# A change to a kernel

A Trainium2 kernel in Tile for eight cores. Each change is traced through the code before it is run; then its result is given, and at the end why.

## The inputs

From the reference program:

~~~python
D_MODEL = 1024
BATCH = 1
SEQ = 512
DEPTH = 1
CHUNK = 64
HEAD_DIM = 64
D_MIX = D_MODEL
N_MIXERS = 4
D_GROUP = D_MIX // N_MIXERS
POOL_WINDOWS = (2, 4, 8, 16)
POOL_GROUPS = len(POOL_WINDOWS)
POOL_CH = D_GROUP // POOL_GROUPS
B_HEADS = D_GROUP // HEAD_DIM
B_LEFT_CHUNKS = 8
B_BAND = (B_LEFT_CHUNKS + 1) * CHUNK
REL_CLIP = 128
C_HEADS = D_GROUP // HEAD_DIM
C_KV_HEADS = 2
C_GRP = C_HEADS // C_KV_HEADS
C_WINDOW = 128
C_WIN_CHUNKS = C_WINDOW // CHUNK
C_BAND = C_WIN_CHUNKS * CHUNK
SGU_GROUPS = 4
SGU_CH = D_GROUP // SGU_GROUPS
SGU_LEN = 128
IN_WIDTHS = (D_GROUP,
             D_GROUP, D_GROUP, D_GROUP,
             C_HEADS * HEAD_DIM, C_KV_HEADS * HEAD_DIM, C_KV_HEADS * HEAD_DIM,
             D_GROUP, D_GROUP)
D_IN = sum(IN_WIDTHS)
IN_SPLITS = [int(s) for s in np.cumsum(IN_WIDTHS)[:-1]]
PEER_HEADS = 8
N_KEYS = 128
N_EXPERTS = N_KEYS * N_KEYS
PEER_TOPK = 16
D_QUERY = 256
D_SUBKEY = D_QUERY // 2
PEER_BLOCK = 128
LN_EPS = 1e-5
NEG = -1e30
def setup_float32(seed: int = 0) -> dict:
    key = jax.random.key(0)
    ks = jax.random.split(key, 24)
    nrm = lambda k, shape, s: jax.random.normal(k, shape, jnp.float32) * s
    L = DEPTH
    return {
        "x": nrm(ks[0], (BATCH, SEQ, D_MODEL), 1.0),
        "ln_in_g": 1.0 + nrm(ks[1], (D_MODEL,), 0.02),
        "ln_in_b": nrm(ks[2], (D_MODEL,), 0.02),
        "w_in": nrm(ks[3], (L, D_MODEL, D_IN), D_MODEL ** -0.5),
        "w_out": nrm(ks[4], (L, D_MIX, D_MODEL), D_MIX ** -0.5 * BETA),
        "pool_lin": nrm(ks[5], (L, POOL_GROUPS, POOL_CH, POOL_CH), POOL_CH ** -0.5),
        "pool_scale": 1.0 + nrm(ks[6], (L, D_GROUP), 0.1),
        "rel_bias": nrm(ks[7], (L, B_HEADS, 2 * REL_CLIP + 1), 0.3),
        "sinks": nrm(ks[8], (L, C_HEADS), 0.5),
        "sgu_ln_g": 1.0 + nrm(ks[9], (L, D_GROUP), 0.02),
        "sgu_ln_b": nrm(ks[10], (L, D_GROUP), 0.02),
        "sgu_w": nrm(ks[11], (L, SGU_GROUPS, SGU_LEN, SGU_LEN), SGU_LEN ** -0.5),
        "sgu_b": 1.0 + nrm(ks[12], (L, SGU_GROUPS, SGU_LEN), 0.01),
        "ln1_g": 1.0 + nrm(ks[13], (L, D_MODEL), 0.02),
        "ln1_b": nrm(ks[14], (L, D_MODEL), 0.02),
        "peer_wq": nrm(ks[15], (L, D_MODEL, PEER_HEADS * D_QUERY), D_MODEL ** -0.5),
        "peer_keys": nrm(ks[16], (L, PEER_HEADS, 2, N_KEYS, D_SUBKEY), D_SUBKEY ** -0.5),
        "expert_u": nrm(ks[17], (L, N_EXPERTS, D_MODEL), D_MODEL ** -0.5),
        "expert_v": nrm(ks[18], (L, N_EXPERTS, D_MODEL), BETA),
        "ln2_g": 1.0 + nrm(ks[19], (L, D_MODEL), 0.02),
        "ln2_b": nrm(ks[20], (L, D_MODEL), 0.02),
    }
def setup_float32(seed=0):
    import zlib
    import numpy as np
    out = dict(_drawn_inputs(seed))
    spreads = {}
    factors = {'sinks': 19.925,
     'sgu_ln_g': 16.424,
     'sgu_ln_b': 10.895,
     'sgu_b': 15.246,
     'ln2_g': 22.858,
     'ln2_b': 23.714,
     'rel_bias': 2.915}
    for name, (base, spread) in spreads.items():
        noise = np.random.default_rng([zlib.crc32(name.encode()), seed]).standard_normal(out[name].shape)
        drawn = base * np.exp(spread * noise) if base else spread * noise
        out[name] = __import__('jax').numpy.asarray(drawn.astype(out[name].dtype))
    for name, factor in factors.items():
        out[name] = (out[name] * factor).astype(out[name].dtype)
    return out
def setup_inputs():
    return {k: jnp.asarray(v).astype(jnp.bfloat16) for k, v in setup_float32(0).items()}
~~~

## The kernel

This version passes the check below.

~~~python
import numpy as np
import ml_dtypes
from contextlib import ExitStack
from concourse import mybir, bass
BF = mybir.dt.bfloat16
F32 = mybir.dt.float32
I32 = mybir.dt.int32
AF = mybir.ActivationFunctionType
OP = mybir.AluOpType
AX = mybir.AxisListType
GR = [list(range(8))]
ALPHA = 2.0 ** 0.25
EPS = 1e-5
NEG = -1e30
ALLC = ("core_a", "core_b", "hbm")
RECTS = ((0, 2, 16), (2, 2, 5), (4, 4, 3), (8, 8, 1))
def input_shard_spec():
    return {
        "peer_wq": (None, None, ALLC),
        "peer_keys": (None, ALLC, None, None, None),
        "expert_u": (None, ALLC, None),
        "expert_v": (None, ALLC, None),
    }
def _tables():
    band = np.zeros((8, 128, 4, 64), np.float32)
    alibi = np.zeros((8, 2, 64, 2, 128), np.float32)
    maskb = np.zeros((8, 128, 512), np.float32)
    sgum = np.zeros((8, 128, 128), np.float32)
    i = np.arange(64)
    for c in range(8):
        for g, w in enumerate((2, 4, 8, 16)):
            for t in range(64):
                tg = 64 * c + t
                n = min(tg + 1, w)
                for s in range(128):
                    sg = 64 * c - 64 + s
                    if sg >= 0 and tg - n < sg <= tg:
                        band[c, s, g, t] += 1.0 / n
                band[c, 64 + t, g, t] -= 1.0
        p = np.arange(128)
        dist = np.abs(64 + i[:, None] - p[None, :]).astype(np.float32)
        for b in range(2):
            for g in range(2):
                h = 2 * b + g
                al = -(2.0 ** (-8.0 * (h + 1.0) / 4)) * dist
                if c == 0:
                    al = np.where(p[None, :] < 64, NEG, al)
                alibi[c, g, :, b, :] = al
        maskb[c, :, 64 * (c + 1):] = NEG
        par = c % 2
        for t in range(64):
            if par:
                sgum[c, t, :64 + t + 1] = 1.0
            else:
                sgum[c, t, 64:64 + t + 1] = 1.0
    tab = np.concatenate([band.reshape(8, 128, 256), alibi.reshape(8, 128, 256), maskb, sgum], axis=2)
    ident = np.eye(128, dtype=np.float32)
    sel = np.zeros((128, 176), np.float32)
    for r in range(8):
        for t in range(16):
            sel[16 * r + t, 112 + t] = 1.0
    const = np.concatenate([ident, sel], axis=1)
    bf = ml_dtypes.bfloat16
    return tab.reshape(1024, 1152).astype(bf), const.astype(bf)
def kernel(tc, ins, outs):
    nc = tc.nc
    with tc.manual_schedule():
        _body(tc, nc, ins, outs)
def _body(tc, nc, ins, outs):
    V, S, P, T, D = nc.vector, nc.scalar, nc.gpsimd, nc.tensor, nc.sync
    tab_np, const_np = _tables()
    tab_d = nc.inline_tensor(tab_np, name="ptab")
    const_d = nc.inline_tensor(const_np, name="pconst")
    ext_d = nc.dram_tensor("extbias", [4, 1024], BF)
    apid = S.partition_id()
    pid = D.partition_id()
    par = pid % 2
    with ExitStack() as es:
        sb = es.enter_context(tc.sbuf_pool(name="sb", bufs=1))
        psA = es.enter_context(tc.psum_pool(name="psA", bufs=4))
        psB = es.enter_context(tc.psum_pool(name="psB", bufs=2))
        def ps1(dt=F32):
            return psA.tile([128, 512] if dt == F32 else [128, 1024], dt, name="ps1", tag="ps1")
        def ps2():
            return psB.tile([128, 1024], F32, name="ps2", tag="ps2")
        def t_(name, shape, dt=BF):
            return sb.tile(shape, dt, name=name)
        epool = tc.sbuf_pool(name="early", bufs=1)
        ep = epool.__enter__()
        def e_(name, shape, dt=BF):
            return ep.tile(shape, dt, name=name)
        def gb_(name, i):
            return sb.tile([128, 1024], BF, name=name, tag="gb%d" % i)
        bigA = t_("bigA", [128, 16, 1024])
        bigB = t_("bigB", [128, 16, 1024])
        UT = t_("UT", [128, 8, 2048])
        wo = sb.tile([128, 8, 1024], BF, name="wo", tag="wo")
        wq = t_("wq", [128, 8, 256])
        w = bigA[:].rearrange("p a b -> p (a b)").rearrange("p (k c) -> p k c", k=8)
        U = bigB
        Vx = bigA
        HW = bigB[:].rearrange("p a b -> p (a b)")
        H = HW[:, 0:8192].rearrange("p (i t) -> p i t", i=16)
        W = HW[:, 8192:16384].rearrange("p (i t) -> p i t", i=16)
        wrm = e_("wrm", [128, 512])
        V.memset(wrm[:], 0.0)
        vecs = e_("vecs", [128, 128])
        P.memset(vecs[:], 0.0)
        mhalf = t_("mhalf", [128, 1], F32)
        P.memset(mhalf[:], -0.5)
        xs = e_("xs", [128, 1024])
        S.dma_start(out=xs[64:128, :], in_=ins["x"][0, bass.ds(apid * 64, 64), :])
        S.dma_start(out=xs[0:64, :], in_=ins["x"][0, bass.ds(((apid + 7) % 8) * 64, 64), :])
        for r, n in ((0, "ln_in_g"), (8, "ln_in_b")):
            S.dma_start(out=vecs[r:r + 8, :], in_=ins[n].rearrange("(k p) -> k p", p=128))
        for r, n in ((16, "ln1_g"), (24, "ln1_b")):
            S.dma_start(out=vecs[r:r + 8, :], in_=ins[n][0].rearrange("(k p) -> k p", p=128))
        S.dma_start(out=vecs[32:34, :], in_=ins["pool_scale"][0].rearrange("(k p) -> k p", p=128))
        ext = e_("ext", [4, 1024])
        D.dma_start(out=ext[:, 383:640], in_=ins["rel_bias"][0])
        const = t_("const", [128, 304])
        D.dma_start(out=const[:], in_=const_d[:, :])
        ident = const[:, 0:128]
        w_in_v = ins["w_in"][0].rearrange("(k p) c -> p k c", p=128)
        def load_w(c0, c1):
            for kh in range(2):
                D.dma_start(out=w[:, 4 * kh:4 * kh + 4, c0:c1], in_=w_in_v[:, 4 * kh:4 * kh + 4, c0:c1])
        load_w(512, 1024)
        tab = e_("tab", [128, 1152])
        D.dma_start(out=tab[:], in_=tab_d[bass.ds(pid * 128, 128), :])
        band = tab[:, 0:256]
        alibi = tab[:, 256:512]
        maskb = tab[:, 512:1024]
        sgum = tab[:, 1024:1152]
        slng = e_("slng", [128, 256])
        slnb = e_("slnb", [128, 256])
        D.dma_start(out=slng[:], in_=ins["sgu_ln_g"][0].partition_broadcast(128))
        D.dma_start(out=slnb[:], in_=ins["sgu_ln_b"][0].partition_broadcast(128))
        load_w(1536, 2048)
        P.tensor_copy(ext[:, 0:383], ext[:, 383:384].to_broadcast([4, 383]))
        P.tensor_copy(ext[:, 640:1024], ext[:, 639:640].to_broadcast([4, 384]))
        D.dma_start(out=ext_d[:, :], in_=ext[:])
        wsl = e_("wsl", [128, 4, 128])
        V.memset(wsl[:], 0.0)
        D.dma_start(out=wsl[0:64, :, 0:64],
                    in_=ins["sgu_w"][0, :, bass.ds(par * 64, 64), 0:64].rearrange("g t s -> t g s"))
        D.dma_start(out=wsl[0:64, :, 64:128],
                    in_=ins["sgu_w"][0, :, bass.ds(par * 64, 64), bass.ds(par * 64, 64)].rearrange("g t s -> t g s"))
        sgb = e_("sgb", [128, 4, 64])
        V.memset(sgb[:], 0.0)
        D.dma_start(out=sgb[0:1, :, :],
                    in_=bass.AP(tensor=ins["sgu_b"], offset=par * 64, ap=[[512, 1], [128, 4], [1, 64]]))
        load_w(0, 512)
        toep = e_("toep", [128, 2, 512])
        for e in range(2):
            src = bass.AP(tensor=ext_d, offset=pid * 64 + 1024 * e, ap=[[1, 64], [2048, 2], [1, 512]])
            D.dma_start(out=toep[64 * e:64 * e + 64, :, :], in_=src)
        load_w(1024, 1536)
        sinkb = t_("sinkb", [128, 2])
        for g in range(2):
            src = bass.AP(tensor=ins["sinks"], offset=g, ap=[[0, 64], [2, 2]])
            D.dma_start(out=sinkb[64 * g:64 * g + 64, :], in_=src, allow_slow_non_contiguous=True)
        lin = e_("lin", [128, 2, 128])
        V.memset(lin[:], 0.0)
        for e in range(2):
            D.dma_start(out=lin[64 * e:64 * e + 64, :, 64 * e:64 * e + 64],
                        in_=ins["pool_lin"][0, e::2].rearrange("g c d -> c g d"))
        wo_v = ins["w_out"][0].rearrange("(k p) c -> p k c", p=128)
        for k0, k1 in ((0, 2), (4, 6), (6, 8), (2, 4)):
            D.dma_start(out=wo[:, k0:k1, :], in_=wo_v[:, k0:k1, :])
        gin = gb_("gin", 0)
        bin_ = gb_("bin_", 1)
        D.dma_start(out=gin[:], in_=ins["ln_in_g"][:].partition_broadcast(128))
        D.dma_start(out=bin_[:], in_=ins["ln_in_b"][:].partition_broadcast(128))
        wq_v = ins["peer_wq"][0].rearrange("(k p) c -> p k c", p=128)
        keys = t_("keys", [128, 2, 128])
        u_v = ins["expert_u"][0].rearrange("(i j) d -> j i d", j=128)
        for i in range(4):
            D.dma_start(out=U[:, 2 * i:2 * i + 2, :], in_=u_v[:, 2 * i:2 * i + 2, :])
        D.dma_start(out=wq[:], in_=wq_v)
        D.dma_start(out=keys[:], in_=ins["peer_keys"][0, 0].rearrange("z n d -> n z d"))
        for i in range(4, 8):
            D.dma_start(out=U[:, 2 * i:2 * i + 2, :], in_=u_v[:, 2 * i:2 * i + 2, :])
        v_v = ins["expert_v"][0].rearrange("(i j) d -> j i d", j=128)
        yT = e_("yT", [128, 10, 128])
        V.memset(yT[:], 0.0)
        ydf = e_("ydf", [128, 2, 64], F32)
        bq = e_("bq", [128, 2, 128])
        V.memset(bq[:], 0.0)
        cq = e_("cq", [128, 2, 128])
        V.memset(cq[:], 0.0)
        ones = t_("ones", [128, 128])
        V.memset(ones[:], 1.0)
        L = t_("L", [128, 4, 128])
        V.memset(L[:], 0.0)
        identf = t_("identf", [128, 128], F32)
        V.tensor_copy(identf[:], ident)
        identa = t_("identa", [128, 128], F32)
        V.tensor_scalar(identa[:], ident, ALPHA, None, op0=OP.mult)
        for i in range(22):
            wp = ps1()
            T.matmul(wp[:], wrm[:, 0:128], wrm[:], start=True, stop=True)
        vps = ps1(BF)
        T.transpose(vps[:, 0:128], vecs[:], ident)
        vecT = t_("vecT", [128, 128], F32)
        V.tensor_copy(vecT[:], vps[:, 0:128])
        cnt = [0]
        def ln_mv(src, n, sep=None):
            cnt[0] += 1
            q = cnt[0]
            m = (n + 511) // 512
            st = t_("st%d" % q, [128, m, 6], F32)
            mv = t_("mv%d" % q, [128, 2], F32)
            rs = t_("rs%d" % q, [128, 1], F32)
            for j in range(m):
                V.bn_stats(st[:, j, :], src[:, j * 512:min(n, j * 512 + 512)])
            V.bn_aggr(mv[:], st[:])
            V.tensor_scalar(rs[:], mv[:, 1:2], EPS, None, op0=OP.add)
            P.tensor_tensor(rs[:], rs[:], mhalf[:], op=OP.pow)
            return mv, rs
        mv, rs = ln_mv(xs, 1024)
        xh = e_("xh", [128, 1024], F32)
        xT = e_("xT", [128, 8, 128])
        xTf = e_("xTf", [128, 8, 128], F32)
        tps = []
        V.tensor_scalar(xh[:], xs[:], mv[:, 0:1], rs[:], op0=OP.subtract, op1=OP.mult)
        for hf in range(2):
            tp = ps1()
            for k in range(4 * hf, 4 * hf + 4):
                T.transpose(tp[:, 128 * (k % 4):128 * (k % 4) + 128], xh[:, 128 * k:128 * k + 128], identf[:])
            tps.append(tp)
        for k in range(4):
            V.tensor_scalar(xT[:, k, :], tps[0][:, 128 * k:128 * k + 128], vecT[:, k:k + 1], vecT[:, 8 + k:9 + k], op0=OP.mult, op1=OP.add)
        for k in range(4, 8):
            S.activation(xT[:, k, :], tps[1][:, 128 * (k - 4):128 * (k - 4) + 128], AF.Identity, bias=vecT[:, 8 + k:9 + k], scale=vecT[:, k:k + 1])
        def nat(p, c0, c1, xx=(0,)):
            n = len(xx) * 8
            for j, x_ in enumerate(xx):
                for k in range(8):
                    T.matmul(p, (xTl if x_ else xT)[:, k, :], w[:, k, c0:c1], start=(j + k == 0), stop=(8 * j + k == n - 1))
        def tra(out, lh, rh):
            for k in range(8):
                T.matmul(out, lh(k), rh(k), start=(k == 0), stop=(k == 7))
        own = lambda k: xT[:, k, 64:128]
        pay1 = e_("pay1", [128, 384])
        kp = ps1()
        for b in range(2):
            tra(kp[:, 64 * b:64 * b + 64], lambda k: w[:, k, 512 + 128 * b:640 + 128 * b], own)
        vp = ps1()
        nat(vp[:, 0:256], 768, 1024)
        S.copy(pay1[:, 0:128], kp[:, 0:128])
        V.tensor_copy(pay1[:, 128:384], vp[:, 0:256])
        ag1 = e_("ag1", [128, 8, 384])
        with tc.collective(replica_groups=GR, shared_outs=[ag1[:]], sems=1) as cc:
            inc = cc.remote_dma_broadcast_einops(ag1[:], pay1[:], remote_sem=cc.sems[0], repeat="R p f -> S p R f")
            cc.wait_inc(cc.sems[0], inc, acquire=[ag1[:]])
        for k in range(4):
            V.tensor_scalar(xTf[:, k, :], tps[0][:, 128 * k:128 * k + 128], vecT[:, k:k + 1], vecT[:, 8 + k:9 + k], op0=OP.mult, op1=OP.add)
        for k in range(4, 8):
            S.activation(xTf[:, k, :], tps[1][:, 128 * (k - 4):128 * (k - 4) + 128], AF.Identity, bias=vecT[:, 8 + k:9 + k], scale=vecT[:, k:k + 1])
        xTl = e_("xTl", [128, 8, 128])
        V.tensor_tensor(xTl[:], xTf[:], xT[:], op=OP.subtract)
        dvp = ps1()
        nat(dvp[:, 0:256], 1792, 2048, (0, 1))
        dv = e_("dv", [128, 256], F32)
        S.activation(dv[:], dvp[:, 0:256], AF.Gelu)
        dup = ps1()
        for b in range(2):
            for j, xx in enumerate((xT, xTl)):
                for k in range(8):
                    T.matmul(dup[:, 64 * b:64 * b + 64], w[:, k, 1536 + 128 * b:1664 + 128 * b], xx[:, k, 64:128], start=(j + k == 0), stop=(j == 1 and k == 7))
        du = e_("du", [128, 2, 64], F32)
        S.activation(du[:].rearrange("p b t -> p (b t)"), dup[:, 0:128], AF.Gelu)
        mvs, rss = ln_mv(dv, 256)
        P.tensor_tensor(wsl[0:64], wsl[0:64], sgum[0:64].unsqueeze(1).to_broadcast([64, 4, 128]), op=OP.mult)
        wt_ps = ps1(BF)
        for g in range(4):
            T.transpose(wt_ps[:, 128 * g:128 * g + 128], wsl[:, g, :], ident)
        dvg = e_("dvg", [128, 256], F32)
        V.scalar_tensor_tensor(dvg[:], dv[:], mvs[:, 0:1], slng[:], op0=OP.subtract, op1=OP.mult)
        V.scalar_tensor_tensor(dvg[:], dvg[:], rss[:], slnb[:], op0=OP.mult, op1=OP.add)
        vn = e_("vn", [128, 256])
        vnl = e_("vnl", [128, 256])
        V.tensor_copy(vn[:], dvg[:])
        wT = e_("wT", [128, 4, 64])
        V.tensor_copy(wT[:], wt_ps[:, 0:512].rearrange("p (g t) -> p g t", g=4)[:, :, 0:64])
        V.tensor_tensor(vnl[:], dvg[:], vn[:], op=OP.subtract)
        biasm = e_("biasm", [128, 2, 512], F32)
        P.tensor_tensor(biasm[:], toep[:, :, ::-1], maskb.unsqueeze(1).to_broadcast([128, 2, 512]), op=OP.add)
        qp = ps1()
        for b in range(2):
            tra(qp[:, 64 * b:64 * b + 64], lambda k: w[:, k, 256 + 128 * b:384 + 128 * b], own)
        ap_ = ps1()
        nat(ap_[:, 0:256], 0, 256)
        for e in range(2):
            sl = slice(64 * e, 64 * e + 64)
            S.mul(bq[sl, :, sl], qp[sl, 0:128].rearrange("p (b t) -> p b t", b=2), 0.125)
        a_sb = e_("a_sb", [128, 256])
        S.copy(a_sb[:], ap_[:, 0:256])
        mx = ps1()
        for b in range(2):
            wr = wT[:, 2 * b:2 * b + 2, :].rearrange("p g t -> p (g t)")
            o = mx[:, 128 * b:128 * b + 128]
            T.matmul(o, vn[:, 128 * b:128 * b + 128], wr, start=True, stop=False)
            T.matmul(o, ones[:], sgb[:, 2 * b:2 * b + 2, :].rearrange("p g t -> p (g t)"), start=False, stop=False)
            T.matmul(o, vnl[:, 128 * b:128 * b + 128], wr, start=False, stop=True)
        def dsl(src, e):
            sl = slice(64 * e, 64 * e + 64)
            return src[sl, 0:256].rearrange("p (b t) -> p b t", b=2)[:, :, sl]
        for e in range(2):
            sl = slice(64 * e, 64 * e + 64)
            V.tensor_tensor(ydf[sl], du[sl], dsl(mx, e), op=OP.mult)
        V.tensor_copy(yT[:, 6:8, 64:128], ydf[:])
        V.tensor_tensor(yT[:, 8:10, 64:128], ydf[:], yT[:, 6:8, 64:128], op=OP.subtract)
        pp = ps1()
        for b in range(2):
            T.matmul(pp[:, 128 * b:128 * b + 128], a_sb[:, 128 * b:128 * b + 128], band[:, 128 * b:128 * b + 128], start=True, stop=True)
        pT = e_("pT", [128, 2, 64])
        for e in range(2):
            S.copy(pT[64 * e:64 * e + 64], dsl(pp, e))
        ya = ps1()
        for b in range(2):
            T.matmul(ya[:, 64 * b:64 * b + 64], lin[:, b, :], pT[:, b, :], start=True, stop=True)
        for b in range(2):
            S.activation(yT[:, b, 64:128], ya[:, 64 * b:64 * b + 64], AF.Copy, scale=vecT[:, 32 + b:33 + b])
        s_b = biasm
        P_b = e_("P_b", [128, 2, 512])
        mb = t_("mb", [128, 2], F32)
        sumb = t_("sumb", [128, 2], F32)
        nmb = t_("nmb", [128, 2], F32)
        def b_scores(b):
            sp_ = ps1()
            T.matmul(sp_[:], bq[:, b, :], ag1[:, :, 64 * b:64 * b + 64], start=True, stop=True)
            V.tensor_tensor_reduce(s_b[:, b, :], sp_[:], biasm[:, b, :], 1.0, -3e38, OP.add, OP.max, mb[:, b:b + 1])
            V.tensor_scalar(nmb[:, b:b + 1], mb[:, b:b + 1], -1.0, None, op0=OP.mult)
            S.activation(P_b[:, b, :], s_b[:, b, :], AF.Exp, bias=nmb[:, b:b + 1], accum_out=sumb[:, b:b + 1])
        cqp = ps1()
        for b in range(2):
            tra(cqp[:, 64 * b:64 * b + 64], lambda k: w[:, k, 1024 + 128 * b:1152 + 128 * b], own)
        for e in range(2):
            sl = slice(64 * e, 64 * e + 64)
            V.tensor_scalar(cq[sl, :, sl], cqp[sl, 0:128].rearrange("p (b t) -> p b t", b=2), 0.125, None, op0=OP.mult)
        wck = e_("wck", [128, 2, 8, 128])
        for b in range(2):
            P.tensor_copy(wck[:, b].rearrange("p k (r c) -> p k r c", r=2),
                          w[:, :, 1280 + 64 * b:1344 + 64 * b].unsqueeze(2).to_broadcast([128, 8, 2, 64]))
        cvp = ps1()
        nat(cvp[:, 0:128], 1408, 1536)
        ckp = ps1()
        for b in range(2):
            tra(ckp[:, 128 * b:128 * b + 128], lambda k: wck[:, b, k, :], lambda k: xT[:, k, :])
        ck = e_("ck", [128, 2, 128])
        S.copy(ck[:].rearrange("p b t -> p (b t)"), ckp[:, 0:256])
        cv2 = e_("cv2", [128, 2, 2, 64])
        V.tensor_copy(cv2[:], cvp[:, 0:128].rearrange("p (b d) -> p b d", b=2).unsqueeze(2).to_broadcast([128, 2, 2, 64]))
        sc_ps = ps1()
        for b in range(2):
            T.matmul(sc_ps[:, 128 * b:128 * b + 128], cq[:, b, :], ck[:, b, :], start=True, stop=True)
        s_c = e_("s_c", [128, 2, 128], F32)
        mc = t_("mc", [128, 2], F32)
        for b in range(2):
            V.tensor_tensor_reduce(s_c[:, b, :], sc_ps[:, 128 * b:128 * b + 128], alibi[:, 128 * b:128 * b + 128], 1.0, -3e38, OP.add, OP.max, mc[:, b:b + 1])
        dsk = t_("dsk", [128, 2], F32)
        V.tensor_tensor(mc[:], mc[:], sinkb[:], op=OP.max)
        V.tensor_tensor(dsk[:], sinkb[:], mc[:], op=OP.subtract)
        nmc = t_("nmc", [128, 2], F32)
        V.tensor_scalar(nmc[:], mc[:], -1.0, None, op0=OP.mult)
        Pc = e_("Pc", [128, 2, 128])
        sumc = t_("sumc", [128, 2], F32)
        for b in range(2):
            S.activation(Pc[:, b, :], s_c[:, b, :], AF.Exp, bias=nmc[:, b:b + 1], accum_out=sumc[:, b:b + 1])
        S.activation(dsk[:], dsk[:], AF.Exp)
        b_scores(0)
        b_scores(1)
        V.tensor_tensor(sumc[:], sumc[:], dsk[:], op=OP.add)
        V.reciprocal(sumc[:], sumc[:])
        for b in range(2):
            V.tensor_scalar(Pc[:, b, :], Pc[:, b, :], sumc[:, b:b + 1], None, op0=OP.mult)
        pct_ps = ps1(BF)
        for b in range(2):
            T.transpose(pct_ps[:, 128 * b:128 * b + 128], Pc[:, b, :], ident)
        PcT = e_("PcT", [128, 2, 128])
        S.copy(PcT[:].rearrange("p b t -> p (b t)"), pct_ps[:, 0:256])
        oc = ps1()
        for b in range(2):
            T.matmul(oc[:, 128 * b:128 * b + 128], cv2[:, b].rearrange("p r d -> p (r d)"), PcT[:, b, :], start=True, stop=True)
        def diag(blk, src, eng):
            for e in range(2):
                f = V.tensor_copy if eng == 0 else S.copy
                f(yT[64 * e:64 * e + 64, blk:blk + 2, 64:128], dsl(src, e))
        x0 = t_("x0", [128, 1024], F32)
        P.tensor_tensor(x0[:], xh[:], gin[:], op=OP.mult)
        P.tensor_tensor(x0[:], x0[:], bin_[:], op=OP.add)
        mix = ps2()
        def mixmm(ks, first=False, last=False):
            for hf in range(2):
                hs = slice(512 * hf, 512 * hf + 512)
                if first:
                    T.matmul(mix[:, hs], identa[:], x0[:, hs], start=True, stop=False)
                for k in ks:
                    T.matmul(mix[:, hs], yT[:, k, :], wo[:, k if k < 8 else k - 2, hs], start=False, stop=(last and k == ks[-1]))
        mixmm((0, 1, 6, 7, 8, 9), first=True)
        PbT = e_("PbT", [128, 2, 4, 128])
        for b in range(2):
            V.reciprocal(sumb[:, b:b + 1], sumb[:, b:b + 1])
            V.tensor_scalar(P_b[:, b, :], P_b[:, b, :], sumb[:, b:b + 1], None, op0=OP.mult)
            pt_ = ps1(BF)
            for t in range(4):
                T.transpose(pt_[:, 128 * t:128 * t + 128], P_b[:, b, 128 * t:128 * t + 128], ident)
            (S.copy if b else V.tensor_copy)(PbT[:, b].rearrange("p t q -> p (t q)"), pt_[:, 0:512])
        diag(4, oc, 1)
        mixmm((4, 5))
        ob = ps1()
        for b in range(2):
            for t in range(4):
                T.matmul(ob[:, 128 * b:128 * b + 128], ag1[:, 2 * t + 1, 128 + 128 * b:256 + 128 * b], PbT[:, b, t, :], start=(t == 0), stop=(t == 3))
        diag(2, ob, 0)
        mixmm((2, 3), last=True)
        mv1, rs1 = ln_mv(mix, 1024)
        nm1 = t_("nm1", [128, 1], F32)
        V.scalar_tensor_tensor(nm1[:], mv1[:, 0:1], -1.0, rs1[:], op0=OP.mult, op1=OP.mult)
        zh = xh
        V.tensor_scalar(zh[:, 0:512], mix[:, 0:512], mv1[:, 0:1], rs1[:], op0=OP.subtract, op1=OP.mult)
        S.activation(zh[:, 512:1024], mix[:, 512:1024], AF.Identity, bias=nm1[:], scale=rs1[:])
        x1o = t_("x1o", [128, 8, 64])
        zps = []
        for hf in range(2):
            zp = ps1()
            for k in range(4 * hf, 4 * hf + 4):
                T.transpose(zp[:, 128 * (k % 4):128 * (k % 4) + 128], zh[:, 128 * k:128 * k + 128], identf[:])
            zps.append(zp)
        for k in range(4):
            V.tensor_scalar(x1o[:, k, :], zps[0][:, 128 * k + 64:128 * k + 128], vecT[:, 16 + k:17 + k], vecT[:, 24 + k:25 + k], op0=OP.mult, op1=OP.add)
        for k in range(4, 8):
            S.activation(x1o[:, k, :], zps[1][:, 128 * (k - 4) + 64:128 * (k - 4) + 128], AF.Identity, bias=vecT[:, 24 + k:25 + k], scale=vecT[:, 16 + k:17 + k])
        g1 = gb_("g1", 0)
        b1 = gb_("b1", 1)
        D.dma_start(out=g1[:], in_=ins["ln1_g"][0].partition_broadcast(128))
        D.dma_start(out=b1[:], in_=ins["ln1_b"][0].partition_broadcast(128))
        for i in range(8):
            D.dma_start(out=Vx[:, 2 * i:2 * i + 2, :], in_=v_v[:, 2 * i:2 * i + 2, :])
        x1T = t_("x1T", [128, 8, 8, 64])
        with tc.collective(replica_groups=GR, shared_outs=[x1T[:]], sems=1) as cc:
            inc = cc.remote_dma_broadcast_einops(x1T[:], x1o[:], remote_sem=cc.sems[0], repeat="R p k t -> S p R k t")
            cc.wait_inc(cc.sems[0], inc, acquire=[x1T[:]])
        x1 = x0
        P.tensor_tensor(x1[:], zh[:], g1[:], op=OP.mult)
        P.tensor_tensor(x1[:], x1[:], b1[:], op=OP.add)
        epool.__exit__(None, None, None)
        post = es.enter_context(tc.sbuf_pool(name="post", bufs=1, reuse_waits="tile"))
        work = es.enter_context(tc.sbuf_pool(name="work", bufs=2, reuse_waits="tile"))
        def p_(name, shape, dt=BF):
            return post.tile(shape, dt, name=name)
        iotaJ = p_("iotaJ", [128, 128, 16])
        P.iota(iotaJ[:], pattern=[[1, 128], [0, 16]], base=0, channel_multiplier=0, allow_small_or_imprecise_dtypes=True)
        iotaR = p_("iotaR", [128, 128])
        P.iota(iotaR[:], pattern=[[1, 128]], base=0, channel_multiplier=0, allow_small_or_imprecise_dtypes=True)
        iotaI = p_("iotaI", [128, 128], I32)
        P.iota(iotaI[:], pattern=[[1, 128]], base=0, channel_multiplier=0)
        keysT = p_("keysT", [128, 2, 128], F32)
        kps = ps1(BF)
        for zz in range(2):
            T.transpose(kps[:, 128 * zz:128 * zz + 128], keys[:, zz, :], ident)
        S.copy(keysT[:].rearrange("p z n -> p (z n)"), kps[:, 0:256])
        for i in range(16):
            up = ps1(BF)
            for k in range(8):
                T.transpose(up[:, 128 * k:128 * k + 128], U[:, i, 128 * k:128 * k + 128], ident)
            dst = UT[:, :, 128 * i:128 * i + 128]
            (V.tensor_copy if i % 5 in (0, 2, 4) else S.copy)(dst, up[:].rearrange("p (k e) -> p k e", k=8))
        qT = post.tile([128, 2, 512], F32, name="qT", tag="qT")
        for zz in range(2):
            qps = ps1()
            for k in range(8):
                T.matmul(qps[:], wq[:, k, 128 * zz:128 * zz + 128], x1T[:, :, k, :], start=(k == 0), stop=(k == 7))
            if zz:
                V.tensor_copy(qT[:, zz, 0:256], qps[:, 0:256])
                S.copy(qT[:, zz, 256:512], qps[:, 256:512])
            else:
                V.tensor_copy(qT[:, zz, :], qps[:])
        sps = ps2()
        for zz in range(2):
            for tt in range(4):
                o = 512 * zz + 128 * tt
                T.matmul(sps[:, o:o + 128], qT[:, zz, 128 * tt:128 * tt + 128], keysT[:, zz, :], start=True, stop=True)
        def u_block(i):
            hp = ps1()
            for k in range(8):
                T.matmul(hp[:], UT[:, k, 128 * i:128 * i + 128], x1T[:, :, k, :], start=(k == 0), stop=(k == 7))
            S.activation(H[:, i, :], hp[:], AF.Gelu)
        sc = p_("sc", [128, 8, 128], I32)
        top = p_("top", [128, 8, 16], F32)
        tmp = p_("tmp", [128, 2, 128], F32)
        for zz in range(2):
            V.scalar_tensor_tensor(sc[:, 4 * zz:4 * zz + 4, :], sps[:, 512 * zz:512 * zz + 512].bitcast(I32).rearrange("p (a n) -> p a n", a=4), -128,
                                   iotaI[:].unsqueeze(1).to_broadcast([128, 4, 128]), op0=OP.bitwise_and, op1=OP.bitwise_or)
            for a in range(4 * zz, 4 * zz + 4, 2):
                for j in range(2):
                    V.max(top[:, a + j, 0:8], sc[:, a + j, :].bitcast(F32))
                for j in range(2):
                    V.match_replace(tmp[:, j, :], top[:, a + j, 0:8], sc[:, a + j, :].bitcast(F32), -3e38)
                for j in range(2):
                    V.max(top[:, a + j, 8:16], tmp[:, j, :])
        topi = top[:].bitcast(I32)
        ti = p_("ti", [128, 8, 16], I32)
        V.tensor_scalar(ti[:, 0:4, :], topi[:, 0:4, :], 127, 7, op0=OP.bitwise_and, op1=OP.logical_shift_left)
        V.tensor_scalar(ti[:, 4:8, :], topi[:, 4:8, :], 127, None, op0=OP.bitwise_and)
        mx1 = p_("mx1", [128, 8], F32)
        V.tensor_scalar(mx1[:], top[:, :, 0], 0.03125, None, op0=OP.add)
        td = p_("td", [128, 8, 16], F32)
        V.tensor_tensor(td[:], top[:], mx1[:].unsqueeze(2).to_broadcast([128, 8, 16]), op=OP.subtract)
        cand = p_("cand", [128, 4, 62], F32)
        cidx = p_("cidx", [128, 4, 62], I32)
        o = 0
        for a0, na, nb in RECTS:
            sh = [128, 4, na, nb]
            for dst, s_, op_ in ((cand, td, OP.add), (cidx, ti, OP.bitwise_or)):
                V.tensor_tensor(dst[:, :, o:o + na * nb].rearrange("p t (a b) -> p t a b", a=na),
                                s_[:, 0:4, a0:a0 + na].unsqueeze(3).to_broadcast(sh),
                                s_[:, 4:8, 0:nb].unsqueeze(2).to_broadcast(sh), op=op_)
            o += na * nb
        key = p_("key", [128, 4, 62], I32)
        V.scalar_tensor_tensor(key[:], cand[:].bitcast(I32), -16384, cidx[:], op0=OP.bitwise_and, op1=OP.bitwise_or)
        kk = p_("kk", [128, 4, 16], F32)
        tm2 = p_("tm2", [128, 4, 62], F32)
        for t in range(4):
            V.max(kk[:, t, 0:8], key[:, t, :].bitcast(F32))
        for t in range(4):
            V.match_replace(tm2[:, t, :], kk[:, t, 0:8], key[:, t, :].bitcast(F32), -3e38)
        for t in range(4):
            V.max(kk[:, t, 8:16], tm2[:, t, :])
        kki = kk[:].bitcast(I32)
        ij = p_("ij", [128, 2, 4, 16], I32)
        kc = p_("kc", [128, 4, 16], I32)
        V.tensor_scalar(kc[:], kki, -16384, None, op0=OP.bitwise_and)
        th = p_("th", [128, 4, 16], F32)
        for i in range(7):
            u_block(i)
        S.activation(th[:], kc[:].bitcast(F32), AF.Tanh, scale=0.5)
        V.tensor_scalar(ij[:, 0], kki, 7, 127, op0=OP.logical_shift_right, op1=OP.bitwise_and)
        V.tensor_scalar(ij[:, 1], kki, 127, None, op0=OP.bitwise_and)
        V.tensor_copy(L[:, :, 0:32].rearrange("p t (q k) -> p q t k", q=2), ij[:])
        ge = p_("ge", [128, 4, 16], F32)
        dn = p_("dn", [128, 4, 16], F32)
        V.tensor_scalar(dn[:], th[:], -1.0, 1.0, op0=OP.mult, op1=OP.add)
        V.reciprocal(dn[:], dn[:])
        V.scalar_tensor_tensor(ge[:], th[:], 1.0, dn[:], op0=OP.add, op1=OP.mult)
        gs = p_("gs", [128, 4], F32)
        V.tensor_reduce(gs[:], ge[:], axis=AX.X, op=OP.add)
        V.reciprocal(gs[:], gs[:])
        V.tensor_tensor(L[:, :, 32:48], ge[:], gs[:].unsqueeze(2).to_broadcast([128, 4, 16]), op=OP.mult)
        lp = ps1(BF)
        for t in range(4):
            T.transpose(lp[:, 128 * t:128 * t + 128], L[:, t, :], ident)
        pay3 = p_("pay3", [64, 512])
        V.tensor_copy(pay3[:], lp[0:64, 0:512])
        Lr = t_("Lr", [128, 3, 64])
        with tc.collective(replica_groups=GR, shared_outs=[Lr[:]], sems=1) as cc:
            inc = 0
            for q in range(3):
                inc += cc.remote_dma_broadcast_einops(Lr[:, q, :], pay3[16 * q:16 * q + 16, :], remote_sem=cc.sems[0],
                                                      rearrange="R k (S t) -> S (R k) t")
            cc.wait_inc(cc.sems[0], inc, acquire=[Lr[:]])
        Hp = H.rearrange("p i (r q t) -> p i r q t", r=8, q=4)
        Wp = W.rearrange("p i (q r t) -> p i q r t", q=4, r=8)
        LrF = p_("LrF", [128, 2, 64], F32)
        V.tensor_copy(LrF[:], Lr[:, 0::2, :])
        Grs = [post.tile([128, 8, 16, 16], BF, name="Gr%d" % p) for p in range(4)]
        ui = [7]
        def u_upto(n):
            while ui[0] < n:
                u_block(ui[0])
                ui[0] += 1
        with tc.collective(replica_groups=GR, shared_outs=[g_[:] for g_ in Grs], sems=4) as cc:
            incs = []
            for p in range(4):
                Bp = work.tile([128, 128, 16], BF, name="Bp")
                Ap = work.tile([128, 16, 128], BF, name="Ap")
                V.tensor_tensor(Bp[:], iotaJ[:], Lr[:, 1, 16 * p:16 * p + 16].unsqueeze(1).to_broadcast([128, 128, 16]), op=OP.is_equal)
                for t in range(16):
                    tt = 16 * p + t
                    V.tensor_scalar(Ap[:, t, :], iotaR[:], LrF[:, 0, tt:tt + 1], LrF[:, 1, tt:tt + 1], op0=OP.is_equal, op1=OP.mult)
                u_upto((10, 12, 14, 15)[p])
                Gs = work.tile([128, 8, 16, 16], BF, name="Gs")
                for hf in range(2):
                    gp = ps2()
                    for t in range(8):
                        T.matmul(gp[:, 128 * t:128 * t + 128], Bp[:, :, 8 * hf + t], Ap[:, 8 * hf + t, :], start=True, stop=True)
                    S.copy(Gs[:].rearrange("p s i t -> p (s i) t")[:, :, 8 * hf:8 * hf + 8].rearrange("p c t -> p t c"),
                           gp[:].rearrange("p (t c) -> p t c", t=8))
                incs.append(cc.remote_dma_broadcast_einops(Grs[p][:], Gs[:], remote_sem=cc.sems[p], rearrange="R p S i t -> S p R i t"))
            u_upto(16)
            for p in range(4):
                cc.wait_inc(cc.sems[p], incs[p], acquire=[Grs[p][:]])
        g2 = gb_("g2", 0)
        b2 = gb_("b2", 1)
        D.dma_start(out=g2[:], in_=ins["ln2_g"][0].partition_broadcast(128))
        D.dma_start(out=b2[:], in_=ins["ln2_b"][0].partition_broadcast(128))
        def wmul(p):
            for i in range(16):
                V.tensor_tensor(Wp[:, i, p], Grs[p][:, :, i, :], Hp[:, i, :, p, :], op=OP.mult)
        yrs = [UT[:, p, 0:1024] for p in range(4)]
        wmul(0)
        with tc.collective(replica_groups=GR, shared_outs=yrs, sems=4) as cc:
            incs = []
            for p in range(4):
                y = ps2()
                for i in range(16):
                    for hf in range(2):
                        T.matmul(y[:, 512 * hf:512 * hf + 512], W[:, i, 128 * p:128 * p + 128], Vx[:, i, 512 * hf:512 * hf + 512], start=(i == 0), stop=(i == 15))
                if p < 3:
                    wmul(p + 1)
                ysb = work.tile([128, 1024], BF, name="ysb")
                S.copy(ysb[:, 0:512], y[:, 0:512])
                V.tensor_copy(ysb[:, 512:1024], y[:, 512:1024])
                incs.append(cc.remote_dma_broadcast_einops(yrs[p], ysb[:], remote_sem=cc.sems[p], rearrange="R (S t) d -> S (R t) d"))
            for p in range(4):
                cc.wait_inc(cc.sems[p], incs[p], acquire=[yrs[p]])
        fin = ps2()
        for hf in range(2):
            hs = slice(512 * hf, 512 * hf + 512)
            T.matmul(fin[:, hs], identa[:], x1[:, hs], start=True, stop=False)
            for p in range(4):
                T.matmul(fin[:, hs], const[:, 176 - 16 * p:304 - 16 * p], yrs[p][:, hs], start=False, stop=(p == 3))
        z2 = post.tile([128, 1024], F32, name="z2", tag="qT")
        mv2, rs2 = ln_mv(fin, 1024)
        o = UT[:, 4, 0:1024]
        og = sb.tile([128, 8, 1024], BF, name="og", tag="wo")[0:64]
        nm2 = t_("nm2", [128, 1], F32)
        V.scalar_tensor_tensor(nm2[:], mv2[:, 0:1], -1.0, rs2[:], op0=OP.mult, op1=OP.mult)
        for hf in range(2):
            hs = slice(512 * hf, 512 * hf + 512)
            S.activation(z2[:, hs], fin[:, hs], AF.Identity, bias=nm2[:], scale=rs2[:])
            V.tensor_tensor(z2[:, hs], z2[:, hs], g2[:, hs], op=OP.mult)
            V.tensor_tensor(o[:, hs], z2[:, hs], b2[:, hs], op=OP.add)
        with tc.collective(replica_groups=GR, shared_outs=[og], sems=1) as cc:
            inc = cc.remote_dma_broadcast_einops(og, o[64:128, :], remote_sem=cc.sems[0], repeat="R p f -> S p R f")
            cc.wait_inc(cc.sems[0], inc, acquire=[og])
        D.dma_start(out=outs[0][0].rearrange("(r t) d -> t r d", r=8), in_=og)
~~~

## The check

Each version is built for the chip and then run in the instruction-level simulator with its race detector on. The run must end, and the outputs must be finite and agree with the reference within bounds. A version can fail by a data race, a semaphore race, a deadlock, NaN or inf, wrong values, a read of memory that it has not written, or a refusal by the build. The simulator fills memory that was never written with NaN and refuses most reads of bytes that still belong to an earlier tile. Tile gives a tile its slot at its first write; tiles of one tag take their slots in the order in which the code first writes them, while other ready work may be reordered; a deadlock over slots is found when the kernel is built.

## Change 1, to the kernel above

~~~diff
--- before.py
+++ after.py
@@ -72,9 +72,6 @@
     tab_d = nc.inline_tensor(tab_np, name="ptab")
     const_d = nc.inline_tensor(const_np, name="pconst")
     ext_d = nc.dram_tensor("extbias", [4, 1024], BF)
-    apid = S.partition_id()
-    pid = D.partition_id()
-    par = pid % 2
     with ExitStack() as es:
         sb = es.enter_context(tc.sbuf_pool(name="sb", bufs=1))
         psA = es.enter_context(tc.psum_pool(name="psA", bufs=4))
@@ -108,7 +105,20 @@
         P.memset(vecs[:], 0.0)
         mhalf = t_("mhalf", [128, 1], F32)
         P.memset(mhalf[:], -0.5)
+        const = t_("const", [128, 304])
+        D.dma_start(out=const[:], in_=const_d[:, :])
+        ident = const[:, 0:128]
+        w_in_v = ins["w_in"][0].rearrange("(k p) c -> p k c", p=128)
+        def load_w(c0, c1, khs=(0, 1)):
+            for kh in khs:
+                D.dma_start(out=w[:, 4 * kh:4 * kh + 4, c0:c1], in_=w_in_v[:, 4 * kh:4 * kh + 4, c0:c1])
+        load_w(512, 1024, (0,))
+        apid = S.partition_id()
+        pid = D.partition_id()
+        par = pid % 2
         xs = e_("xs", [128, 1024])
+        ext = e_("ext", [4, 1024])
+        S.dma_start(out=ext[:, 383:640], in_=ins["rel_bias"][0])
         S.dma_start(out=xs[64:128, :], in_=ins["x"][0, bass.ds(apid * 64, 64), :])
         S.dma_start(out=xs[0:64, :], in_=ins["x"][0, bass.ds(((apid + 7) % 8) * 64, 64), :])
         for r, n in ((0, "ln_in_g"), (8, "ln_in_b")):
@@ -116,41 +126,32 @@
         for r, n in ((16, "ln1_g"), (24, "ln1_b")):
             S.dma_start(out=vecs[r:r + 8, :], in_=ins[n][0].rearrange("(k p) -> k p", p=128))
         S.dma_start(out=vecs[32:34, :], in_=ins["pool_scale"][0].rearrange("(k p) -> k p", p=128))
-        ext = e_("ext", [4, 1024])
-        D.dma_start(out=ext[:, 383:640], in_=ins["rel_bias"][0])
-        const = t_("const", [128, 304])
-        D.dma_start(out=const[:], in_=const_d[:, :])
-        ident = const[:, 0:128]
-        w_in_v = ins["w_in"][0].rearrange("(k p) c -> p k c", p=128)
-        def load_w(c0, c1):
-            for kh in range(2):
-                D.dma_start(out=w[:, 4 * kh:4 * kh + 4, c0:c1], in_=w_in_v[:, 4 * kh:4 * kh + 4, c0:c1])
-        load_w(512, 1024)
+        load_w(512, 1024, (1,))
+        wsl = e_("wsl", [128, 4, 128])
+        V.memset(wsl[:], 0.0)
+        D.dma_start(out=wsl[0:64, :, 0:64],
+                    in_=ins["sgu_w"][0, :, bass.ds(par * 64, 64), 0:64].rearrange("g t s -> t g s"))
+        D.dma_start(out=wsl[0:64, :, 64:128],
+                    in_=ins["sgu_w"][0, :, bass.ds(par * 64, 64), bass.ds(par * 64, 64)].rearrange("g t s -> t g s"))
         tab = e_("tab", [128, 1152])
         D.dma_start(out=tab[:], in_=tab_d[bass.ds(pid * 128, 128), :])
         band = tab[:, 0:256]
         alibi = tab[:, 256:512]
         maskb = tab[:, 512:1024]
         sgum = tab[:, 1024:1152]
+        load_w(1536, 2048)
+        P.tensor_copy(ext[:, 0:383], ext[:, 383:384].to_broadcast([4, 383]))
+        P.tensor_copy(ext[:, 640:1024], ext[:, 639:640].to_broadcast([4, 384]))
+        D.dma_start(out=ext_d[:, :], in_=ext[:])
         slng = e_("slng", [128, 256])
         slnb = e_("slnb", [128, 256])
         D.dma_start(out=slng[:], in_=ins["sgu_ln_g"][0].partition_broadcast(128))
         D.dma_start(out=slnb[:], in_=ins["sgu_ln_b"][0].partition_broadcast(128))
-        load_w(1536, 2048)
-        P.tensor_copy(ext[:, 0:383], ext[:, 383:384].to_broadcast([4, 383]))
-        P.tensor_copy(ext[:, 640:1024], ext[:, 639:640].to_broadcast([4, 384]))
-        D.dma_start(out=ext_d[:, :], in_=ext[:])
-        wsl = e_("wsl", [128, 4, 128])
-        V.memset(wsl[:], 0.0)
-        D.dma_start(out=wsl[0:64, :, 0:64],
-                    in_=ins["sgu_w"][0, :, bass.ds(par * 64, 64), 0:64].rearrange("g t s -> t g s"))
-        D.dma_start(out=wsl[0:64, :, 64:128],
-                    in_=ins["sgu_w"][0, :, bass.ds(par * 64, 64), bass.ds(par * 64, 64)].rearrange("g t s -> t g s"))
+        load_w(0, 512)
         sgb = e_("sgb", [128, 4, 64])
         V.memset(sgb[:], 0.0)
         D.dma_start(out=sgb[0:1, :, :],
                     in_=bass.AP(tensor=ins["sgu_b"], offset=par * 64, ap=[[512, 1], [128, 4], [1, 64]]))
-        load_w(0, 512)
         toep = e_("toep", [128, 2, 512])
         for e in range(2):
             src = bass.AP(tensor=ext_d, offset=pid * 64 + 1024 * e, ap=[[1, 64], [2048, 2], [1, 512]])
@@ -166,22 +167,13 @@
             D.dma_start(out=lin[64 * e:64 * e + 64, :, 64 * e:64 * e + 64],
                         in_=ins["pool_lin"][0, e::2].rearrange("g c d -> c g d"))
         wo_v = ins["w_out"][0].rearrange("(k p) c -> p k c", p=128)
-        for k0, k1 in ((0, 2), (4, 6), (6, 8), (2, 4)):
-            D.dma_start(out=wo[:, k0:k1, :], in_=wo_v[:, k0:k1, :])
-        gin = gb_("gin", 0)
-        bin_ = gb_("bin_", 1)
-        D.dma_start(out=gin[:], in_=ins["ln_in_g"][:].partition_broadcast(128))
-        D.dma_start(out=bin_[:], in_=ins["ln_in_b"][:].partition_broadcast(128))
         wq_v = ins["peer_wq"][0].rearrange("(k p) c -> p k c", p=128)
         keys = t_("keys", [128, 2, 128])
         u_v = ins["expert_u"][0].rearrange("(i j) d -> j i d", j=128)
-        for i in range(4):
-            D.dma_start(out=U[:, 2 * i:2 * i + 2, :], in_=u_v[:, 2 * i:2 * i + 2, :])
-        D.dma_start(out=wq[:], in_=wq_v)
-        D.dma_start(out=keys[:], in_=ins["peer_keys"][0, 0].rearrange("z n d -> n z d"))
-        for i in range(4, 8):
-            D.dma_start(out=U[:, 2 * i:2 * i + 2, :], in_=u_v[:, 2 * i:2 * i + 2, :])
         v_v = ins["expert_v"][0].rearrange("(i j) d -> j i d", j=128)
+        def load_u(i0, i1):
+            for i in range(i0, i1):
+                D.dma_start(out=U[:, 2 * i:2 * i + 2, :], in_=u_v[:, 2 * i:2 * i + 2, :])
         yT = e_("yT", [128, 10, 128])
         V.memset(yT[:], 0.0)
         ydf = e_("ydf", [128, 2, 64], F32)
@@ -200,10 +192,6 @@
         for i in range(22):
             wp = ps1()
             T.matmul(wp[:], wrm[:, 0:128], wrm[:], start=True, stop=True)
-        vps = ps1(BF)
-        T.transpose(vps[:, 0:128], vecs[:], ident)
-        vecT = t_("vecT", [128, 128], F32)
-        V.tensor_copy(vecT[:], vps[:, 0:128])
         cnt = [0]
         def ln_mv(src, n, sep=None):
             cnt[0] += 1
@@ -215,8 +203,7 @@
             for j in range(m):
                 V.bn_stats(st[:, j, :], src[:, j * 512:min(n, j * 512 + 512)])
             V.bn_aggr(mv[:], st[:])
-            V.tensor_scalar(rs[:], mv[:, 1:2], EPS, None, op0=OP.add)
-            P.tensor_tensor(rs[:], rs[:], mhalf[:], op=OP.pow)
+            P.scalar_tensor_tensor(rs[:], mv[:, 1:2], EPS, mhalf[:], op0=OP.add, op1=OP.pow)
             return mv, rs
         mv, rs = ln_mv(xs, 1024)
         xh = e_("xh", [128, 1024], F32)
@@ -224,6 +211,10 @@
         xTf = e_("xTf", [128, 8, 128], F32)
         tps = []
         V.tensor_scalar(xh[:], xs[:], mv[:, 0:1], rs[:], op0=OP.subtract, op1=OP.mult)
+        vps = ps1(BF)
+        T.transpose(vps[:, 0:128], vecs[:], ident)
+        vecT = t_("vecT", [128, 128], F32)
+        V.tensor_copy(vecT[:], vps[:, 0:128])
         for hf in range(2):
             tp = ps1()
             for k in range(4 * hf, 4 * hf + 4):
@@ -253,13 +244,18 @@
         ag1 = e_("ag1", [128, 8, 384])
         with tc.collective(replica_groups=GR, shared_outs=[ag1[:]], sems=1) as cc:
             inc = cc.remote_dma_broadcast_einops(ag1[:], pay1[:], remote_sem=cc.sems[0], repeat="R p f -> S p R f")
+            P.memset(wo[0:1, :, 0:1], 0.0)
             cc.wait_inc(cc.sems[0], inc, acquire=[ag1[:]])
-        for k in range(4):
-            V.tensor_scalar(xTf[:, k, :], tps[0][:, 128 * k:128 * k + 128], vecT[:, k:k + 1], vecT[:, 8 + k:9 + k], op0=OP.mult, op1=OP.add)
-        for k in range(4, 8):
-            S.activation(xTf[:, k, :], tps[1][:, 128 * (k - 4):128 * (k - 4) + 128], AF.Identity, bias=vecT[:, 8 + k:9 + k], scale=vecT[:, k:k + 1])
+        for k0, k1 in ((0, 2), (6, 8), (4, 6), (2, 4)):
+            D.dma_start(out=wo[:, k0:k1, :], in_=wo_v[:, k0:k1, :])
+        D.dma_start(out=keys[:], in_=ins["peer_keys"][0, 0].rearrange("z n d -> n z d"))
+        D.dma_start(out=wq[:], in_=wq_v)
+        load_u(0, 4)
+        for k in range(8):
+            S.activation(xTf[:, k, :], tps[k // 4][:, 128 * (k % 4):128 * (k % 4) + 128], AF.Identity, bias=vecT[:, 8 + k:9 + k], scale=vecT[:, k:k + 1])
         xTl = e_("xTl", [128, 8, 128])
-        V.tensor_tensor(xTl[:], xTf[:], xT[:], op=OP.subtract)
+        V.tensor_tensor(xTl[:, 0:4], xTf[:, 0:4], xT[:, 0:4], op=OP.subtract)
+        V.tensor_tensor(xTl[:, 4:8], xTf[:, 4:8], xT[:, 4:8], op=OP.subtract)
         dvp = ps1()
         nat(dvp[:, 0:256], 1792, 2048, (0, 1))
         dv = e_("dv", [128, 256], F32)
@@ -340,15 +336,12 @@
         for e in range(2):
             sl = slice(64 * e, 64 * e + 64)
             V.tensor_scalar(cq[sl, :, sl], cqp[sl, 0:128].rearrange("p (b t) -> p b t", b=2), 0.125, None, op0=OP.mult)
-        wck = e_("wck", [128, 2, 8, 128])
-        for b in range(2):
-            P.tensor_copy(wck[:, b].rearrange("p k (r c) -> p k r c", r=2),
-                          w[:, :, 1280 + 64 * b:1344 + 64 * b].unsqueeze(2).to_broadcast([128, 8, 2, 64]))
         cvp = ps1()
         nat(cvp[:, 0:128], 1408, 1536)
         ckp = ps1()
         for b in range(2):
-            tra(ckp[:, 128 * b:128 * b + 128], lambda k: wck[:, b, k, :], lambda k: xT[:, k, :])
+            for e in range(2):
+                tra(ckp[64 * e:64 * e + 64, 128 * b:128 * b + 128], lambda k: w[:, k, 1280 + 64 * b:1344 + 64 * b], lambda k: xT[:, k, :])
         ck = e_("ck", [128, 2, 128])
         S.copy(ck[:].rearrange("p b t -> p (b t)"), ckp[:, 0:256])
         cv2 = e_("cv2", [128, 2, 2, 64])
@@ -388,15 +381,13 @@
             for e in range(2):
                 f = V.tensor_copy if eng == 0 else S.copy
                 f(yT[64 * e:64 * e + 64, blk:blk + 2, 64:128], dsl(src, e))
-        x0 = t_("x0", [128, 1024], F32)
-        P.tensor_tensor(x0[:], xh[:], gin[:], op=OP.mult)
-        P.tensor_tensor(x0[:], x0[:], bin_[:], op=OP.add)
         mix = ps2()
         def mixmm(ks, first=False, last=False):
             for hf in range(2):
                 hs = slice(512 * hf, 512 * hf + 512)
                 if first:
-                    T.matmul(mix[:, hs], identa[:], x0[:, hs], start=True, stop=False)
+                    for k in range(4 * hf, 4 * hf + 4):
+                        T.matmul(mix[:, 128 * k:128 * k + 128], xTf[:, k, :], identa[:], start=True, stop=False)
                 for k in ks:
                     T.matmul(mix[:, hs], yT[:, k, :], wo[:, k if k < 8 else k - 2, hs], start=False, stop=(last and k == ks[-1]))
         mixmm((0, 1, 6, 7, 8, 9), first=True)
@@ -433,17 +424,19 @@
             V.tensor_scalar(x1o[:, k, :], zps[0][:, 128 * k + 64:128 * k + 128], vecT[:, 16 + k:17 + k], vecT[:, 24 + k:25 + k], op0=OP.mult, op1=OP.add)
         for k in range(4, 8):
             S.activation(x1o[:, k, :], zps[1][:, 128 * (k - 4) + 64:128 * (k - 4) + 128], AF.Identity, bias=vecT[:, 24 + k:25 + k], scale=vecT[:, 16 + k:17 + k])
+        x1T = t_("x1T", [128, 8, 8, 64])
+        with tc.collective(replica_groups=GR, shared_outs=[x1T[:]], sems=1) as cc:
+            inc = cc.remote_dma_broadcast_einops(x1T[:], x1o[:], remote_sem=cc.sems[0], repeat="R p k t -> S p R k t")
+            P.memset(U[0:1, 8:16, 0:1], 0.0)
+            cc.wait_inc(cc.sems[0], inc, acquire=[x1T[:]])
+        load_u(4, 8)
         g1 = gb_("g1", 0)
         b1 = gb_("b1", 1)
         D.dma_start(out=g1[:], in_=ins["ln1_g"][0].partition_broadcast(128))
         D.dma_start(out=b1[:], in_=ins["ln1_b"][0].partition_broadcast(128))
         for i in range(8):
             D.dma_start(out=Vx[:, 2 * i:2 * i + 2, :], in_=v_v[:, 2 * i:2 * i + 2, :])
-        x1T = t_("x1T", [128, 8, 8, 64])
-        with tc.collective(replica_groups=GR, shared_outs=[x1T[:]], sems=1) as cc:
-            inc = cc.remote_dma_broadcast_einops(x1T[:], x1o[:], remote_sem=cc.sems[0], repeat="R p k t -> S p R k t")
-            cc.wait_inc(cc.sems[0], inc, acquire=[x1T[:]])
-        x1 = x0
+        x1 = t_("x1", [128, 1024], F32)
         P.tensor_tensor(x1[:], zh[:], g1[:], op=OP.mult)
         P.tensor_tensor(x1[:], x1[:], b1[:], op=OP.add)
         epool.__exit__(None, None, None)
~~~

### Trace

1. The diff, hunk by hunk.
 - `apid`, `pid`, `par` move below the first loads.
 - `const`, `ident`, `load_w` move up; `load_w` gains `khs`, and the load of columns 512:1024 is split. The `rel_bias` load goes to the S queue.
 - `wsl`, `tab`, `ext_d`, `slng`, `sgb`, `load_w(0, 512)` are reordered. `gin`, `bin_` go. The `wo`, `keys`, `wq`, `U` loads are deferred and `load_u` is defined.
 - `vps`/`vecT` move after `xh`. `ln_mv` uses one Pool `scalar_tensor_tensor`.
 - The ag1 collective gains `P.memset(wo[0:1, :, 0:1], 0.0)`, followed by the deferred loads. All of `xTf` is made on S; `xTl` is made in two halves.
 - `wck` goes; `ckp` is written as 64-partition halves.
 - `x0` goes; `mix` (psB, two banks) is seeded by eight `xTf` matmuls.
 - The x1T collective precedes the g1/b1/Vx loads, with a `U` memset; `x1` becomes its own tile.

2. Names and registers. `apid` is first used by the `xs` loads on S, below its definition; `pid` and `par` are first used by `wsl`, `tab`, `sgb`, `toep`, also below. `load_w(512, 1024, (0,))` fills k 0..3 and `(1,)` fills k 4..7, so `w[:, 0:8, 512:1024]` is complete before `kp` and `vp`. Columns 1536:2048, 0:512 and 1024:1536 keep the default `khs=(0, 1)`. Closed.

3. Is `ext` whole before it reaches DRAM? S loads columns 383:640; Pool fills 0:383 from 383 and 640:1024 from 639, and D then stores `ext[:]`. The three parts cover 0:1024, and the tile's dependencies order S, Pool and D. The `toep` loads remain after the store in D's code order. `wsl` is zeroed by V before both loads. Closed.

4. `P.scalar_tensor_tensor(rs[:], mv[:, 1:2], EPS, mhalf[:], op0=OP.add, op1=OP.pow)`: (var + EPS) ** -0.5, the same value as the two removed instructions. All operands are [128, 1] F32 in SBUF, so Pool's lack of PSUM access is not met, even for `ln_mv(mix, 1024)`: V does the PSUM reads. `mhalf` is set at the start. The Trainium skill does not say whether Pool takes this instruction with pow; the old line used pow on Pool in another form. A small risk remains.

5. PSUM slots of tag ps1, four buffers. After 22 `wp` come `vps`, `tps[0]`, `tps[1]`, `kp`; `vp` takes the slot of `vps`, whose reader is the `vecT` copy written earlier. The last reads of `tps[0]` are the S activations for k 0..3, written before `dvp`. S then goes on to k 4..7 on `tps[1]`, also written before `dup`. Nothing waits backwards.

6. `P.memset(wo[0:1, :, 0:1], 0.0)` and then four `wo` loads covering 0:2, 6:8, 4:6, 2:4, so all eight planes are written after the memset and the zeros vanish. Could this block the collective? The loads on D wait for Pool, and Pool's send waits for `pay1`, fed by columns 512:1024, already issued on D. No cycle. The memset of `U[0:1, 8:16, 0:1]` is likewise covered by `load_u(4, 8)`, planes 8..15; planes 0..7 come from `load_u(0, 4)`. The transposes of `U` come later. `keys` and `wq` are also loaded before `keysT` and `qps`. Closed.

7. `ckp`: for b=0, e=0 the output is partitions 0:64, columns 0:128; e=1 is partitions 64:128; then b=1 at columns 128:256. lhsT is `w[:, k, 1280 + 64b : 1344 + 64b]`, [128, 64]; rhs is `xT[:, k, :]`, [128, 128]; the output is [64, 128]. Start partitions 0 and 64 are legal column tiles. Does the start of b=1 damage b=0? It clears the bits of quadrants 0 and 1, not the data, and the b=0 group has already had its k=7. The values survive, and both halves hold the same head, as `wck` gave. Closed.

8. `gb` tags 0 and 1 now have g1/b1 first, same shape. `x1` [128, 1024] F32 takes 4 KiB where `x0` did, and `wck` (4 KiB) is gone, so space does not grow. `x1` is written by Pool before the second `tensor_tensor` and the `fin` matmul. `Vx` loads overwrite `w` after its last reads, tracked on `bigA`.

9. The seed of `mix`. For hf=0:
 `for k in range(4 * hf, 4 * hf + 4):`
 `T.matmul(mix[:, 128 * k:128 * k + 128], xTf[:, k, :], identa[:], start=True, stop=False)`.
 The product is `xTf[:, k, :].T @ identa`, i.e. ALPHA times the normalised input's columns 128k..128k+127 by token: the right value and shape, in fp32. `mix` is [128, 1024] F32, so columns 0:512 are one 2 KiB bank. What do four starts in one bank leave? The Trainium skill's PSUM page states that a first matmul clears the written-bits of the whole bank over the quadrants it writes; here M=128, so all four quadrants.

10. By hand, bank 0:
 - k=0: bits cleared, columns 0:128 written, bits set on 0:128.
 - k=1: all bits cleared, set on 128:256; columns 0:128 keep data with bit clear.
 - k=2: bits only on 256:384.
 - k=3: bits only on 384:512.
 Next in `mixmm((0, 1, 6, 7, 8, 9), first=True)` comes `T.matmul(mix[:, hs], yT[:, 0, :], wo[:, 0, hs], start=False, ...)` over 0:512. Columns 384:512 add; columns 0:384 have clear bits, so they are overwritten. The seed is lost there. From k=1 of `yT` on, all bits are set and adding works.

11. Could another line restore it? hf=1 repeats the same in bank 1 with k=4..7: columns 512:896 lose the seed, 896:1024 keep it. Matmuls complete in program order, so no reordering saves it. The same page names this case: the earlier group's next matmul without the flag replaces its partial sum, and no error is raised. The later `mixmm((4, 5))` and `mixmm((2, 3), last=True)` only add mixer terms. The old line used one start per bank with N=512, so it never met this.

12. Size and kind. In 768 of 1024 columns the residual ALPHA·x0, of order 1.2, is missing before the first layer norm, so `mv1`, `rs1`, `zh`, `x1o` and `x1` are all wrong, and with them routing and the final residual. Rows 0..63 have zero `yT`, so their columns 0:384 and 512:896 become 0, but the kept 256 columns give nonzero variance: no NaN. Every byte read was written. By the PSUM page's rule the result is finite and wrong on every core.

13. Weighing. The certain fault is the repeated `start=True` within each bank of `mix`, met on every schedule. The Pool pow form of step 4 is only a possible refusal at build. Names, slots, gates and `ckp` close. The forecast is wrong values: the run ends with finite outputs that do not match the reference.

Verdict before the run: it gives wrong values (chance of passing: 5 in 100).

### Result

The version was refused by the build.

~~~text
ValueError: I-235: Engine Pool is invalid for TensorScalarPtr instruction. Must be DVE. A scalar_tensor_tensor runs only on the Vector engine (DVE), and the compiler refuses the program. Use nc.vector.scalar_tensor_tensor
~~~

## Trying a fix

Step 4 left this refusal open: I-235 rejects `P.scalar_tensor_tensor` in `ln_mv` as TensorScalarPtr on Pool. The form that passed, V add then Pool pow, replaces it. Steps 9 to 11 found the next fault, repeated starts seeding `mix`; one full-width start per bank cures that.

~~~diff
--- before.py
+++ after.py
@@ -204,5 +204,6 @@
                 V.bn_stats(st[:, j, :], src[:, j * 512:min(n, j * 512 + 512)])
             V.bn_aggr(mv[:], st[:])
-            P.scalar_tensor_tensor(rs[:], mv[:, 1:2], EPS, mhalf[:], op0=OP.add, op1=OP.pow)
+            V.tensor_scalar(rs[:], mv[:, 1:2], EPS, None, op0=OP.add)
+            P.tensor_tensor(rs[:], rs[:], mhalf[:], op=OP.pow)
             return mv, rs
         mv, rs = ln_mv(xs, 1024)
@@ -386,9 +387,9 @@
             for hf in range(2):
                 hs = slice(512 * hf, 512 * hf + 512)
+                for k in ks:
+                    T.matmul(mix[:, hs], yT[:, k, :], wo[:, k if k < 8 else k - 2, hs], start=(first and k == ks[0]), stop=(last and k == ks[-1]))
                 if first:
                     for k in range(4 * hf, 4 * hf + 4):
-                        T.matmul(mix[:, 128 * k:128 * k + 128], xTf[:, k, :], identa[:], start=True, stop=False)
-                for k in ks:
-                    T.matmul(mix[:, hs], yT[:, k, :], wo[:, k if k < 8 else k - 2, hs], start=False, stop=(last and k == ks[-1]))
+                        T.matmul(mix[:, 128 * k:128 * k + 128], xTf[:, k, :], identa[:], start=False, stop=False)
         mixmm((0, 1, 6, 7, 8, 9), first=True)
         PbT = e_("PbT", [128, 2, 4, 128])
~~~

Both `ln_mv` instructions are forms that passed before. In each bank of `mix`, the first `yT` matmul now starts all 512 columns over all 128 partitions, so every later matmul, the four `xTf` seeds included, adds. No tile is added. What remains is what the refusal may have hidden: the 64-partition halves of `ckp`, the deferred loads behind the memsets, or a race. Those looked closed in the trace, so a pass is likely. Chance of passing: 82 in 100.

The patched version passed the check.

The run confirms that the patched version builds and agrees with the reference; it was not run on a chip. The patch cures the refusal for the check. It gives up the fused Pool instruction, and the `xTf` seed of each bank now waits behind the six mixer matmuls; flagging only the first seed of each bank was another place to mend. The two hunks were tested only together, so the second is not proven alone.

## Why change 1 failed

The deciding rule, that a `scalar_tensor_tensor` runs only on the Vector engine, comes from the message. Before the change every such call was on `V`, and Pool's part of `ln_mv` was a `tensor_tensor` with pow. For `mix`, the rule is the one in the Trainium skill's PSUM page: a start clears the written-bits of its whole bank over the quadrants it writes. One start of 512 columns per bank had kept the old seed whole. No run showed that fault by itself.

On a chip. The build refuses this version, so no program exists and nothing reaches a chip.

The trace in hindsight. Step 4 quoted the deciding line and asked whether Pool takes this instruction, but answered only with operand shapes, memory and the fact that "the old line used pow on Pool in another form". It ended at "A small risk remains". The legality of the instruction on Pool was left unsettled, yet step 13 ranked it below a numerical fault. A refusal by the build comes before any value exists, so it had to be settled first. The forecast of step 13 and the verdict, wrong values from a run that ends, did not come about: there was no run.

The printed code gave a hint, not a proof: every other `scalar_tensor_tensor` is on `V`, while `P` carries `tensor_tensor`, `tensor_copy`, `memset` and `iota`. The rule itself is the checker's.

Steps 9 to 12 found a second fault, which the patched version removes with one full-width start per bank. By the PSUM page the reasoning holds, with 768 of 1024 columns losing the seed, but no version with that fault alone was run.

To carry over. When a change puts a new kind of instruction on an engine, by fusing or by moving work, check that the instruction is allowed on that engine, apart from whether its ALU operation and operands are: `scalar_tensor_tensor` is Vector only. Settle a possible build refusal before weighing a fault that needs a run, since a refused program gives no values.
